# A change to a kernel

A Trainium2 kernel in Tile for eight cores. Each change is traced through the code before it is run; then its result is given, and at the end why.

## The inputs

From the reference program:

~~~python
D_MODEL = 2048
BATCH = 1
SEQ = 512
DEPTH = 2
CONV_CH = 1024
CONV_GROUPS = 8
CONV_K = 31
MLA_HEADS = 8
QK_NOPE = 128
QK_ROPE = 64
V_HEAD = 128
Q_RANK = 512
KV_RANK = 512
ROPE_BASE = 10000.0
Q_BLOCK = 128
MLA_WIDTH = MLA_HEADS * V_HEAD
HGRN_HEADS = 16
HGRN_EXPAND = 128
HGRN_FDIM = HGRN_HEADS * HGRN_EXPAND
HGRN_HEAD_V = D_MODEL // HGRN_HEADS
HGRN_CHUNK = 64
EPS = 1e-6
N_EVEN = (DEPTH + 1) // 2
N_ODD = DEPTH // 2
EVEN_MIX = CONV_CH + MLA_WIDTH
EVEN_IN = 3 * CONV_CH + Q_RANK + KV_RANK + QK_ROPE + MLA_WIDTH
ODD_IN = 2 * HGRN_FDIM + 2 * D_MODEL
kernel_name = "hybrid_conv_mla_hgrn2_gated"
_drawn_inputs = setup_float32
def setup_float32(seed: int = 0) -> dict:
    key = jax.random.key(0)
    ks = jax.random.split(key, 18)
    def nrm(k, shape, scale):
        return jax.random.normal(k, shape, jnp.float32) * scale
    def gain(k, shape):
        return 1.0 + 0.02 * jax.random.normal(k, shape, jnp.float32)
    return {
        "x": nrm(ks[0], (BATCH, SEQ, D_MODEL), 1.0),
        "ev_norm_g": gain(ks[1], (N_EVEN, D_MODEL)),
        "ev_w_in": nrm(ks[2], (N_EVEN, D_MODEL, EVEN_IN), D_MODEL ** -0.5),
        "conv_w": nrm(ks[3], (N_EVEN, CONV_K, CONV_CH), CONV_K ** -0.5),
        "conv_b": nrm(ks[4], (N_EVEN, CONV_CH), 0.02),
        "conv_ln_g": gain(ks[5], (N_EVEN, CONV_CH)),
        "conv_ln_b": nrm(ks[6], (N_EVEN, CONV_CH), 0.02),
        "mla_q_norm_g": gain(ks[7], (N_EVEN, Q_RANK)),
        "mla_w_uq": nrm(ks[8], (N_EVEN, Q_RANK, MLA_HEADS, QK_NOPE + QK_ROPE), Q_RANK ** -0.5),
        "mla_kv_norm_g": gain(ks[9], (N_EVEN, KV_RANK)),
        "mla_w_ukv": nrm(ks[10], (N_EVEN, KV_RANK, MLA_HEADS, QK_NOPE + V_HEAD), KV_RANK ** -0.5),
        "ev_w_out": nrm(ks[11], (N_EVEN, EVEN_MIX, D_MODEL), EVEN_MIX ** -0.5),
        "od_norm_g": gain(ks[12], (N_ODD, D_MODEL)),
        "od_w_in": nrm(ks[13], (N_ODD, D_MODEL, ODD_IN), D_MODEL ** -0.5),
        "hgrn_lb_logits": nrm(ks[14], (DEPTH, HGRN_FDIM), 0.5),
        "hgrn_norm_g": gain(ks[15], (N_ODD, HGRN_HEAD_V)),
        "od_w_out": nrm(ks[16], (N_ODD, D_MODEL, D_MODEL), D_MODEL ** -0.5),
        "final_norm_g": gain(ks[17], (D_MODEL,)),
    }
def setup_float32(seed=0):
    import zlib
    import numpy as np
    out = dict(_drawn_inputs(seed))
    spreads = {}
    factors = {'ev_norm_g': 4.98,
     'conv_b': 12.136,
     'conv_ln_g': 27.148,
     'conv_ln_b': 27.199,
     'mla_q_norm_g': 8.0,
     'mla_kv_norm_g': 8.0,
     'od_norm_g': 8.511,
     'hgrn_norm_g': 37.979,
     'final_norm_g': 7.983}
    for name, (base, spread) in spreads.items():
        noise = np.random.default_rng([zlib.crc32(name.encode()), seed]).standard_normal(out[name].shape)
        drawn = base * np.exp(spread * noise) if base else spread * noise
        out[name] = __import__('jax').numpy.asarray(drawn.astype(out[name].dtype))
    for name, factor in factors.items():
        out[name] = (out[name] * factor).astype(out[name].dtype)
    return out
def setup_inputs():
    return {k: jnp.asarray(v).astype(jnp.bfloat16) for k, v in setup_float32(0).items()}
~~~

## The kernel

This version passes the check below. Parts that the changes do not touch are left out, as marked.

~~~python
from contextlib import ExitStack
import numpy as np
from concourse import mybir
import concourse.bass as bass
F32 = mybir.dt.float32
BF = mybir.dt.bfloat16
U16 = mybir.dt.uint16
F16 = mybir.dt.float16
ALU = mybir.AluOpType
ACT = mybir.ActivationFunctionType
AX = mybir.AxisListType
R8 = ("core_a", "core_b", "hbm")
GROUP = [list(range(8))]
EPS = 1e-6
def input_shard_spec():
    return {
        "conv_w": (None, None, R8),
        "conv_b": (None, R8),
        "conv_ln_g": (None, R8),
        "conv_ln_b": (None, R8),
        "mla_w_uq": (None, None, R8, None),
        "mla_w_ukv": (None, None, R8, None),
# ... lines 23 to 28 left out
def _consts():
# ... lines 30 to 34 left out
    dup = (p[:, None] % 64 == p[None, :] % 64).astype(np.float32)
    bfc = np.concatenate([ident, neg, dup], axis=1)
    inv = 1.0 / (10000.0 ** (np.arange(0, 64, 2, dtype=np.float32) / np.float32(64)))
    ang = np.arange(512, dtype=np.float32)[None, :] * inv.astype(np.float32)[:, None]
    cs = np.concatenate([np.cos(ang), np.cos(ang), -np.sin(ang), np.sin(ang)], axis=0)
    pair = (p[:, None] // 2 == p[None, :] // 2).astype(np.float32)
    perm = (p[None, :] == (p[:, None] % 2) * 64 + p[:, None] // 2).astype(np.float32)
    own = []
    for r in range(8):
        own += [cs[:, r * 64:(r + 1) * 64], np.tile(np.arange(8)[None, :] == r, (128, 1))]
    f32c = np.concatenate([cs, pair] + own, axis=1).astype(np.float32)
    f16c = np.concatenate([ident, ones, center, perm], axis=1)
    s, t = p[:, None], p[None, :]
    masks = [(s == t)]
    for h in (1, 2, 4, 8, 16):
        masks.append((s // (2 * h) == t // (2 * h)) & ((s // h) % 2 == 0) & ((t // h) % 2 == 1))
    mk = np.concatenate([m.astype(np.float32) for m in masks], axis=1)
    return bfc, f32c, f16c, mk
def kernel(tc, ins, outs):
    nc = tc.nc
    V, S, G, T = nc.vector, nc.scalar, nc.gpsimd, nc.tensor
# ... lines 56 to 64 left out
    W_od = ins["od_w_in"][0]
    pid = nc.sync.partition_id()
    with tc.sbuf_pool(name="pp", bufs=1) as P, tc.psum_pool(name="ps", bufs=1) as PS, ExitStack() as es:
        es1 = ExitStack()
        P1 = es1.enter_context(tc.sbuf_pool(name="p1", bufs=1))
        K = es1.enter_context(tc.sbuf_pool(name="k1", bufs=2))
        def pmm(name="mm"):
            return PS.tile([128, 512], F32, name=name, tag="mm", bufs=6)
        def ptp(name="tp", dt=BF):
            return PS.tile([128, 512 if dt == F32 else 1024], dt, name=name, tag="tp", bufs=2)
        mhalf = P.tile([128, 1], F32, name="mhalf")
        G.memset(mhalf[:], -0.5)
        def rpow(ap):
            G.tensor_tensor(ap, ap, mhalf[:].to_broadcast(list(ap.shape)), op=ALU.pow)
        turn = [0]
        def bcast(src, mine, name):
            turn[0] += 1
            with tc.collective(replica_groups=GROUP, shared_outs=[src[:]], sems=1, stream=turn[0]) as cc:
                inc = cc.remote_dma_broadcast_einops(src[:], mine[:], remote_sem=cc.sems[0], repeat="R p f -> S p R f")
                cc.wait_inc(cc.sems[0], inc, acquire=[src[:]])
        bfc = P.tile([128, 384], BF, name="bfc")
        f32c = P.tile([128, 512], F32, name="f32c")
        dupf = P.tile([128, 128], F32, name="dupf")
        f16c = P.tile([128, 512], F16, name="f16c")
        ident, neg, dup = (bfc[:, i * 128:(i + 1) * 128] for i in range(3))
        cs = f32c[:]
        identh, onesh, centerh, permh = (f16c[:, i * 128:(i + 1) * 128] for i in range(4))
        rows = P1.tile([128, 128], BF, name="rows")
        rowg = P1.tile([16, 128], BF, name="rowg")
        xh = P1.tile([128, 1024], BF, name="xh")
        wA = [P1.tile([128, 16, 128], BF, name=f"wA{i}") for i in range(5)]
        def loadA(i, off):
            nc.sync.dma_start(out=wA[i][:], in_=W_in[:, bass.ds(pid * 128 + off, 128)].rearrange("(k p) c -> p k c", p=128))
        nc.sync.dma_start(out=xh[:], in_=x[bass.ds(pid * 64, 64), :].rearrange("t (h c) -> (t h) c", h=2))
        nc.scalar.dma_start(out=dupf[:], in_=f32c_d[:, 512:640])
        nc.scalar.dma_start(out=f16c[:], in_=f16c_d[:])
        nc.scalar.dma_start(out=rowg[:], in_=ins["ev_norm_g"][:, :].rearrange("o (k c) -> (o k) c", c=128))
        nc.scalar.dma_start(out=bfc[:], in_=bfc_d[:])
        csx = P1.tile([128, 72], F32, name="csx")
        def loadA_part(i, off, p0, p1):
            for h in range(2):
                nc.sync.dma_start(out=wA[i][:, h * 8 + 2 * p0:h * 8 + 2 * p1, :],
                                  in_=W_in[bass.ds(h * 1024 + p0 * 256, (p1 - p0) * 256), bass.ds(pid * 128 + off, 128)].rearrange("(k p) c -> p k c", p=128))
        loadA(0, 3072)
        loadA_part(1, 0, 0, 2)
        nc.sync.dma_start(out=csx[:], in_=f32c_d[:, bass.ds(pid * 72 + 640, 72)])
        man = ExitStack()
        ET = mybir.EngineType
        man.enter_context(tc.manual_schedule(engines={ET.PE, ET.Activation, ET.DVE, ET.SP}))
        kbs = [[P.tile([128, 512], BF, name=f"kbs{h}{i}") for i in range(7)] for h in range(2)]
        qbs = [[P.tile([128, 512], BF, name=f"qbs{h}{i}") for i in range(7)] for h in range(2)]
        Adiag = [P.tile([128, 512], BF, name=f"Adiag{h}") for h in range(2)]
        ss0 = P.tile([128, 4], F32, name="ss0")
        junk = P1.tile([128, 1024], BF, name="junk")
        S.activation(junk[:, 0:768], xh[:, 0:768], ACT.Square, accum_out=ss0[:, 0:1])
        V.tensor_tensor(junk[:, 768:1024], xh[:, 768:1024], xh[:, 768:1024], op=ALU.mult)
        V.tensor_reduce(ss0[:, 2:3], junk[:, 768:1024], axis=AX.X, op=ALU.add)
        vec_src = [
            (0, 31, ins["conv_w"][0]),
# ... lines 124 to 128 left out
        ]
        for n_, (o, n, src) in enumerate(vec_src):
            nc.scalar.dma_start(out=rows[o:o + n, :], in_=src)
        rowb = P1.tile([7, 128], BF, name="rowb")
        vec_srcb = [
# ... lines 134 to 139 left out
        T.matmul(pst[:, 0:1], lhsT=dupf[:], rhs=ss0[:, 0:1], start=False, stop=True)
        V.tensor_scalar(ss0[:, 1:2], pst[:, 0:1], 1.0 / 2048, EPS, op0=ALU.mult, op1=ALU.add)
        rpow(ss0[:, 1:2])
        dg0 = P1.tile([128, 128], F16, name="dg0")
# ... lines 144 to 146 left out
        g_ev = P.tile([128, 16], F32, name="g_ev")
        V.tensor_copy(g_ev[:], vpg[:, 0:16])
        mineH = [P1.tile([128, 256], F16, name=f"mineH{p}") for p in range(4)]
        evH = [P1.tile([128, 8, 256], F16, name=f"evH{p}") for p in range(4)]
# ... lines 151 to 159 left out
        for _ in range(5):
            T.matmul(warm[:], lhsT=xh[:, 0:128], rhs=xh[:, 0:512], start=True, stop=True)
        with tc.collective(replica_groups=GROUP, shared_outs=[e[:] for e in evH], sems=4, stream="h") as cc:
            incs = [cc.remote_dma_broadcast_einops(evH[p][:], mineH[p][:], remote_sem=cc.sems[p], repeat="R p f -> S p R f") for p in range(4)]
            for p in range(4):
                cc.wait_inc(cc.sems[p], incs[p], acquire=[evH[p][:]])
        V.tensor_copy(wA[1][0:1, 4, 0:1], mineH[3][0:1, 0:1])
        V.tensor_copy(wA[1][0:1, 12, 0:1], mineH[3][0:1, 0:1])
        loadA_part(1, 0, 2, 4)
        for n_, (o, n, src) in enumerate(vec_srcb):
            nc.sync.dma_start(out=rowb[o:o + n, :], in_=src)
        loadA(2, 1024)
        wkp = P1.tile([128, 16, 64], BF, name="wkp")
        nc.sync.dma_start(out=wkp[:], in_=W_in[:, 4096:4160].rearrange("(k p) c -> p k c", p=128))
        loadA(4, 2048)
        wuq = P1.tile([128, 4, 192], BF, name="wuq")
        nc.sync.dma_start(out=wuq[:], in_=ins["mla_w_uq"][0, :, 0, :].rearrange("(k p) c -> p k c", p=128))
        wukv = P1.tile([128, 4, 256], BF, name="wukv")
        nc.sync.dma_start(out=wukv[:], in_=ins["mla_w_ukv"][0, :, 0, :].rearrange("(k p) c -> p k c", p=128))
        nc.sync.dma_start(out=f32c[:], in_=f32c_d[:, 0:512])
        xr = P.tile([128, 4, 256], BF, name="xr")
        wo1 = P.tile([128, 16, 256], BF, name="wo1")
        mk = P.tile([128, 6, 128], U16, name="mk")
        wB = [P.tile([128, 16, 256], BF, name=f"wB{i}") for i in range(4)]
        def srcB(off):
            return W_od[:, bass.ds(pid * 256 + off, 256)].rearrange("(k p) c -> p k c", p=128)
        def paced(first, after, dst, src):
            V.tensor_copy(first, after)
            nc.sync.dma_start(out=dst, in_=src)
        KORD = [(p, jj, h) for p in range(4) for jj in range(2) for h in range(2)]
        def kidx(p, jj, h):
            return h * 8 + 2 * p + jj
        def put_ss(dst, src, n):
            V.tensor_copy(dst[:, 0:n], src)
            V.tensor_tensor(dst[:, n:2 * n], src, dst[:, 0:n], op=ALU.subtract)
        def get_ss(dst, src):
            V.tensor_reduce(dst, src.rearrange("p r (c b) -> p b r c", c=2), axis=AX.XY, op=ALU.add)
        for t_ in kbs[0] + qbs[0] + kbs[1] + qbs[1] + Adiag:
            V.tensor_copy(t_[0:1, 0:1], mineH[3][0:1, 0:1])
            G.memset(t_[:], 0.0)
        def gemmA(i, part=range(16), ps=None):
            ps = ps or pmm(f"psA{i}")
            for n_ in part:
                p, jj, h = KORD[n_]
                T.matmul(ps[:].rearrange("p (r t) -> p r t", r=8), lhsT=wA[i][:, kidx(p, jj, h), :],
                         rhs=evH[p][:, :, (jj * 2 + h) * 64:(jj * 2 + h + 1) * 64], start=(n_ == 0), stop=(n_ == 15))
            return ps
        LW = 512 + 64 + 8
        mineL = P1.tile([128, LW], F16, name="mineL")
# ... lines 209 to 214 left out
        vec = P.tile([128, 64], F32, name="vec")
        V.tensor_copy(vec[:, 0:42], vps[:, 0:42])
        NT = 21
        cwh = P.tile([128, 31], F32, name="cwh")
        cw, cb, lng, lnb = vec[:, 0:31], vec[:, 31:32], vec[:, 32:33], vec[:, 33:34]
        g_od, ghn = vec[:, 42:44], vec[:, 48:49]
        gl = P.tile([128, 9], F32, name="gl")
        V.tensor_tensor(gl[:, 1:9], vec[:, 34:42], csx[:, 64:72], op=ALU.mult)
        V.tensor_reduce(gl[:, 0:1], gl[:, 1:9], axis=AX.X, op=ALU.add)
        gemmA(0, range(8, 16), ps)
        sqL = K.tile([128, 512], BF, name="sqL", bufs=1)
        S.activation(sqL[:], ps[:], ACT.Square)
        V.tensor_scalar(mineL[:, 0:512], ps[:], gl[:, 0:1], None, op0=ALU.mult)
        gemmA(1, range(8, 16), ps_v)
        pss = pmm("pssL")
        for b in range(4):
            T.matmul(pss[:, b:b + 1], lhsT=sqL[:, b * 128:(b + 1) * 128], rhs=onesh[:, 0:1], start=True, stop=True)
        der = P.tile([128, 48], F32, name="der")
        lng2, lnb2, lbm1, oml = der[:, 31:32], der[:, 32:33], der[:, 34:36], der[:, 42:44]
        V.tensor_scalar(der[:, 31:33], vec[:, 32:34], 0.5, None, op0=ALU.mult)
        V.tensor_scalar(der[:, 40:42], vec[:, 32:34], 0.25, None, op0=ALU.mult)
        diags = P1.tile([128, NT, 128], BF, name="diags")
        def tap(j):
            V.tensor_scalar(diags[:, j, :], ident, cw[:, j:j + 1], 0.5, op0=ALU.mult, op1=ALU.mult)
        V.tensor_scalar(cwh[:], cw, 0.5, None, op0=ALU.mult)
        u = P1.tile([128, 544], F16, name="u")
        V.memset(u[:, 0:32], 0.0)
        for j in range(16):
            tap(j)
        put_ss(mineL[:, 576:584], pss[:, 0:4], 4)
        wkr = P1.tile([128, 16, 128], BF, name="wkr")
        V.tensor_copy(wkr[:, :, 0:64], wkp[:])
        V.tensor_copy(wkr[:, :, 64:96], wkp[:, :, 32:64])
        V.tensor_copy(wkr[:, :, 96:128], wkp[:, :, 0:32])
        ps_g = gemmA(2)
        ops = {}
        def op(name):
            def reg(f):
                ops[name] = f
                return f
            return reg
        D = {}
        kp0 = P1.tile([128, 64], BF, name="kp0")
        evL = P1.tile([128, 8, LW], F16, name="evL")
        @op("Mpk")
        def _():
            D["pk"] = pk = pmm("pk")
            for n_, (p, jj, h) in enumerate(KORD):
                T.matmul(pk[:, 0:64], lhsT=wkr[:, kidx(p, jj, h), :], rhs=mineH[p][:, (jj * 2 + h) * 64:(jj * 2 + h + 1) * 64], start=(n_ == 0), stop=(n_ == 15))
        @op("Mvpb")
        def _():
            D["vpb"] = ptp("vpb")
            T.transpose(D["vpb"][:, 0:7], rowb[:], ident[0:7, 0:7])
        @op("Mkp0")
        def _():
            V.tensor_tensor(kp0[:], D["pk"][:, 0:64], csx[:, 0:64], op=ALU.mult)
        @op("Mdupm")
        def _():
            T.matmul(pss[:, 64:128], lhsT=dup, rhs=kp0[:], start=True, stop=True)
        @op("MmLc")
        def _():
            S.copy(mineL[:, 512:576], pss[:, 64:128])
            bcast(evL, mineL, "evL")
        @op("MpcA")
        def _():
            paced(wA[3][0:1, 0, 0:1], mineL[0:1, 575:576], wA[3][:], W_in[:, bass.ds(pid * 128 + 4160, 128)].rearrange("(k p) c -> p k c", p=128))
            nc.sync.dma_start(out=xr[:], in_=x[:, bass.ds(pid * 256, 256)].rearrange("(b p) c -> p b c", p=128))
            nc.sync.dma_start(out=wo1[:], in_=ins["ev_w_out"][0].rearrange("(k p) c -> p k c", p=128))
            nc.sync.dma_start(out=mk[:], in_=mk_d[:].rearrange("p (m c) -> p m c", m=6))
            nc.sync.dma_start(out=wB[1][:], in_=srcB(2048))
            nc.sync.dma_start(out=wB[0][:], in_=srcB(0))
        @op("Mtg")
        def _():
            D["tg"] = K.tile([128, 512], F32, name="tg", tag="tg", bufs=1)
            S.activation(D["tg"][:], ps_g[:], ACT.Tanh, scale=0.5)
        @op("Mu")
        def _():
            V.scalar_tensor_tensor(u[:, 32:544], D["tg"][:], 1.0, ps_v[:], op0=ALU.add, op1=ALU.mult)
        @op("MdgA")
        def _():
            for j in range(16, NT):
                tap(j)
        acc = P1.tile([128, 512], F32, name="acc")
        def tapD(j):
            @op(f"Mtap{j - NT}")
            def _():
                us = u[:, 2 + j:2 + j + 512]
                if j == NT:
                    V.tensor_scalar(acc[:], us, cwh[:, j:j + 1], None, op0=ALU.mult)
                else:
                    V.scalar_tensor_tensor(acc[:], us, cwh[:, j:j + 1], acc[:], op0=ALU.mult, op1=ALU.add)
# ... lines 306 to 308 left out
        def _():
            D["y"] = ps_y = pmm("ps_y")
            for j in range(NT):
                T.matmul(ps_y[:], lhsT=diags[:, j, :], rhs=u[:, 2 + j:2 + j + 512], start=(j == 0), stop=(j == NT - 1))
        yb = K.tile([128, 512], F16, name="yb", bufs=1)
        @op("Myb")
        def _():
            V.scalar_tensor_tensor(yb[:], D["y"][:], cb, acc[:], op0=ALU.add, op1=ALU.add)
        @op("Mvc")
        def _():
            V.tensor_copy(vec[:, 42:49], D["vpb"][:, 0:7])
        @op("Mlb1")
        def _():
            V.tensor_tensor(der[:, 36:38], vec[:, 44:46], vec[:, 46:48], op=ALU.subtract)
        @op("Mlb2")
        def _():
            S.activation(der[:, 38:40], der[:, 36:38], ACT.Tanh, scale=0.5)
        @op("Mlb3")
        def _():
            V.tensor_scalar(lbm1, der[:, 38:40], 1.0, -0.5, op0=ALU.add, op1=ALU.mult)
            V.tensor_scalar(oml, der[:, 38:40], 1.0, 0.5, op0=ALU.add, op1=ALU.mult)
        saz = P1.tile([128, 512], F32, name="saz")
        @op("Maz0")
        def _():
            D["z"] = gemmA(4, range(2))
        @op("Maz1")
        def _():
            gemmA(4, range(2, 16), D["z"])
        @op("Mtzz")
        def _():
            D["tz"] = K.tile([128, 512], F32, name="tz", bufs=1)
            S.activation(D["tz"][:], D["z"][:], ACT.Tanh, scale=0.5)
        @op("Msaz")
        def _():
            V.scalar_tensor_tensor(saz[:], D["tz"][:], 1.0, D["z"][:], op0=ALU.add, op1=ALU.mult)
        @op("Mpc0")
        def _():
            D["c"] = [pmm("ps_c0")]
            for b in range(2):
                T.matmul(D["c"][0][:, b * 128:(b + 1) * 128], lhsT=yb[:, b * 128:(b + 1) * 128], rhs=centerh, start=True, stop=True)
        @op("Mpc1")
        def _():
            D["c"].append(pmm("ps_c1"))
            for b in range(2):
                T.matmul(D["c"][1][:, b * 128:(b + 1) * 128], lhsT=yb[:, (b + 2) * 128:(b + 3) * 128], rhs=centerh, start=True, stop=True)
        ln_sb = K.tile([128, 512], F16, name="ln_sb", bufs=1)
        ln_ss = K.tile([128, 8], F32, name="ln_ss", bufs=1)
        @op("Msq")
        def _():
            jk = K.tile([128, 128], BF, name="ln_jk", bufs=1)
            for c in range(4):
                S.activation(jk[:], D["c"][c // 2][:, (c % 2) * 128:(c % 2 + 1) * 128], ACT.Square, accum_out=ln_ss[:, c:c + 1])
            G.tensor_scalar(ln_ss[:, 4:8], ln_ss[:, 0:4], 1.0 / 128, EPS, op0=ALU.mult, op1=ALU.add)
            rpow(ln_ss[:, 4:8])
        @op("Mlsb")
        def _():
            for a in (1, 0):
                V.tensor_copy(ln_sb[:, a * 256:(a + 1) * 256], D["c"][a][:, 0:256])
        @op("Mdgl")
        def _():
            D["ldg"] = []
            for c in range(4):
                dg = K.tile([128, 128], F16, name="dgl", bufs=4)
                V.tensor_scalar(dg[:], identh, ln_ss[:, 4 + c:5 + c], None, op0=ALU.mult)
                D["ldg"].append(dg)
        @op("Mlnn")
        def _():
            D["yn"] = o = pmm("ln_n")
            for c in range(4):
                T.matmul(o[:, c * 128:(c + 1) * 128], lhsT=ln_sb[:, c * 128:(c + 1) * 128], rhs=D["ldg"][c][:], start=True, stop=True)
        y2 = K.tile([128, 512], F32, name="y2", bufs=1)
        ty = K.tile([128, 512], F32, name="ty", bufs=1)
        mineA = P1.tile([128, 512], BF, name="mineA")
        evA = P.tile([128, 8, 512], BF, name="evA")
        @op("My2")
        def _():
            S.activation(y2[:], D["yn"][:], ACT.Identity, scale=der[:, 40:41], bias=der[:, 41:42])
        @op("Mty")
        def _():
            S.activation(ty[:], D["yn"][:], ACT.Tanh, scale=lng2, bias=lnb2)
        @op("Ms1")
        def _():
            D["s1"] = K.tile([128, 512], F32, name="s1", tag="tg", bufs=1)
            V.tensor_tensor(D["s1"][:], y2[:], saz[:], op=ALU.mult)
        @op("MmA")
        def _():
            V.scalar_tensor_tensor(mineA[:], ty[:], 1.0, D["s1"][:], op0=ALU.add, op1=ALU.mult)
            bcast(evA, mineA, "evA")
        wrot = P1.tile([128, 4, 128], BF, name="wrot")
        ssl = P.tile([128, 2, 4], F32, name="ssl")
        rk = P.tile([128, 4], F32, name="rk")
        rq = P.tile([128, 4], F32, name="rq")
        rkb = P.tile([128, 512], F32, name="rkb")
        kpT = P1.tile([128, 512], F16, name="kpT")
        qT = P1.tile([128, 512], F16, name="qT")
        qpT = P1.tile([128, 512], F16, name="qpT")
        kT = P1.tile([128, 512], F16, name="kT")
        vM = P1.tile([128, 4, 128], F16, name="vM")
        @op("Mwrot")
        def _():
            V.tensor_copy(wrot[:, :, 0:64], wuq[:, :, 128:192])
            V.tensor_copy(wrot[:, :, 64:96], wuq[:, :, 160:192])
            V.tensor_copy(wrot[:, :, 96:128], wuq[:, :, 128:160])
        @op("Mssl")
        def _():
            get_ss(ssl[:, 1, :], evL[:, 4:8, 576:584])
            get_ss(ssl[:, 0, :], evL[:, 0:4, 576:584])
            G.tensor_scalar(rk[:], ssl[:, 1, :], 1.0 / 512, EPS, op0=ALU.mult, op1=ALU.add)
            rpow(rk[:])
            G.tensor_scalar(rq[:], ssl[:, 0, :], 192.0 / 512, 192 * EPS, op0=ALU.mult, op1=ALU.add)
            rpow(rq[:])
        @op("MkpT")
        def _():
            V.tensor_copy(kpT[:].rearrange("p (r t) -> p r t", r=8), evL[:, :, 512:576])
        @op("Mdgk")
        def _():
            D["dgk"] = []
            for b in range(4):
                dg = K.tile([128, 128], F16, name="dgk", bufs=4)
                V.tensor_scalar(dg[:], identh, rk[:, b:b + 1], None, op0=ALU.mult)
                D["dgk"].append(dg)
        @op("Mrkps")
        def _():
            D["rkps"] = pmm("rk_ps")
            for b in range(4):
                T.matmul(D["rkps"][:, b * 128:(b + 1) * 128], lhsT=onesh, rhs=D["dgk"][b][:], start=True, stop=True)
        @op("Mrkbc")
        def _():
            S.copy(rkb[:], D["rkps"][:])
        def projT(w, slot0):
            ps = pmm("pproj")
            for k in range(4):
                T.matmul(ps[:], lhsT=w(k), rhs=evL[:, slot0 + k, 0:512], start=(k == 0), stop=(k == 3))
            return ps
        @op("MkTp")
        def _():
            D["kTp"] = projT(lambda k: wukv[:, k, 0:128], 4)
        @op("MkT")
        def _():
            V.tensor_tensor(kT[:], D["kTp"][:], rkb[:], op=ALU.mult)
        @op("Mpq")
        def _():
            D["pq"] = projT(lambda k: wuq[:, k, 0:128], 0)
        @op("MqT")
        def _():
            S.copy(qT[:], D["pq"][:])
        @op("Mpqp")
        def _():
            D["pqp"] = projT(lambda k: wrot[:, k, :], 0)
        @op("MqpT")
        def _():
            V.tensor_tensor(qpT[:], D["pqp"][:], cs, op=ALU.mult)
        @op("Mpsv")
        def _():
            D["psv"] = psv = pmm("psv")
            for b in range(4):
                for k in range(4):
                    T.matmul(psv[:, b * 128:(b + 1) * 128], lhsT=evL[:, 4 + k, b * 128:(b + 1) * 128], rhs=wukv[:, k, 128:256], start=(k == 0), stop=(k == 3))
        @op("MvM")
        def _():
            for i in range(4):
                S.activation(vM[:, i, :], D["psv"][:, i * 128:(i + 1) * 128], ACT.Copy, scale=rk[:, i:i + 1])
        sbz = P1.tile([128, 512], F32, name="sbz")
        mineB = [P.tile([128, 256], BF, name=f"mineB{h}") for h in range(2)]
        evB = [P.tile([128, 8, 256], BF, name=f"evB{h}", tag=f"evB{h}") for h in range(2)]
        mxs = [K.tile([128, 4], F32, name=f"mx{i}", bufs=1) for i in range(4)]
        pes = [K.tile([128, 512], F16, name=f"pe{i}", bufs=1) for i in range(4)]
        pTs = {}
        def attn(i):
# ... lines 478 to 481 left out
            def _():
                D["sc", i] = ps = pmm("ps_s")
                T.matmul(ps[:, 0:n], lhsT=qT[:, tok], rhs=kT[:, 0:n], start=True, stop=False)
                T.matmul(ps[:, 0:n], lhsT=qpT[:, tok], rhs=kpT[:, 0:n], start=False, stop=False)
                T.matmul(ps[:, i * 128:n], lhsT=ident, rhs=neg, start=False, stop=True)
            @op(f"Mmx{i}")
            def _():
                V.reduce_max(mx[:, 0:1], D["sc", i][:, 0:n], axis=AX.X)
                V.tensor_scalar(mx[:, 1:2], mx[:, 0:1], rq[:, i:i + 1], -1.0, op0=ALU.mult, op1=ALU.mult)
            @op(f"Me{i}")
            def _():
                S.activation(pe[:, 0:n], D["sc", i][:, 0:n], ACT.Exp, scale=rq[:, i:i + 1], bias=mx[:, 1:2], accum_out=mx[:, 2:3])
            @op(f"Msn{i}")
            def _():
                V.reciprocal(mx[:, 3:4], mx[:, 2:3])
                V.tensor_scalar(pe[:, 0:n], pe[:, 0:n], mx[:, 3:4], None, op0=ALU.mult)
            @op(f"Mpt{i}")
            def _():
                D["pt", i] = tp = ptp("tpP", F16)
                for j in range(i + 1):
                    T.transpose(tp[:, j * 128:(j + 1) * 128], pe[:, j * 128:(j + 1) * 128], identh)
            @op(f"MpT{i}")
            def _():
                pTs[i] = K.tile([128, n], F16, name=f"pT{i}", bufs=1)
                (S.copy if i % 2 == 0 else V.tensor_copy)(pTs[i][:], D["pt", i][:, 0:n])
            @op(f"Mpv{i}")
            def _():
                h = i // 2
                if ("o", h) not in D:
                    D["o", h] = pmm("ps_o")
                for j in range(i + 1):
                    T.matmul(D["o", h][:, (i % 2) * 128:(i % 2 + 1) * 128], lhsT=vM[:, j, :], rhs=pTs[i][:, j * 128:(j + 1) * 128], start=(j == 0), stop=(j == i))
        for i in range(4):
            attn(i)
        def bz(a):
            cols = slice(a * 256, (a + 1) * 256)
            def mm(part):
                for n_ in part:
                    p, jj, h = KORD[n_]
                    T.matmul(D["bz", a][:, 0:256].rearrange("p (r t) -> p r t", r=4), lhsT=wA[3][:, kidx(p, jj, h), :],
                             rhs=evH[p][:, 4 * a:4 * a + 4, (jj * 2 + h) * 64:(jj * 2 + h + 1) * 64], start=(n_ == 0), stop=(n_ == 15))
            @op(f"Mbz{a}a")
            def _():
                D["bz", a] = pmm(f"ps_bz{a}")
                mm(range(8))
            @op(f"Mbz{a}b")
            def _():
                mm(range(8, 16))
            @op(f"Mtz{a}")
            def _():
                D["tb", a] = K.tile([128, 256], F32, name=f"tb{a}", bufs=1)
                S.activation(D["tb", a][:], D["bz", a][:, 0:256], ACT.Tanh, scale=0.5)
            @op(f"Msbz{a}")
            def _():
                V.scalar_tensor_tensor(sbz[:, cols], D["tb", a][:], 1.0, D["bz", a][:, 0:256], op0=ALU.add, op1=ALU.mult)
            @op(f"MmB{a}")
            def _():
                V.scalar_tensor_tensor(mineB[a][:], D["o", a][:, 0:256], 0.5, sbz[:, cols], op0=ALU.mult, op1=ALU.mult)
                bcast(evB[a], mineB[a], f"evB{a}")
        bz(0)
        bz(1)
        dum = P.tile([128, 2], F32, name="dum")
        @op("MdumA")
        def _():
            S.activation(dum[:, 0:1], ty[:, 0:1], ACT.Sigmoid, scale=0.0)
        m1 = [[P.tile([128, 256 + 4 * m], BF, name=f"m1_{h}{m}") for m in range(2)] for h in range(2)]
        sq1 = [P.tile([128, 512], BF, name=f"sq1{h}") for h in range(2)]
        px = {}
        def xhalf(h):
            def mm(m, ks):
                for k in ks:
                    rhs = evA[:, k, h * 256:(h + 1) * 256] if k < 8 else evB[h][:, k - 8, :]
                    T.matmul(px[h, m][:, 0:256], lhsT=wo1[:, k, m * 128:(m + 1) * 128], rhs=rhs, start=False, stop=(k == 15), skip_group_check=True)
            def group(m):
                @op(f"Mxr{h}{m}")
                def _():
                    px[h, m] = pmm(f"ps_x{m}")
                    for b in range(2):
                        T.matmul(px[h, m][:, b * 128:(b + 1) * 128], lhsT=xr[:, h * 2 + b, m * 128:(m + 1) * 128], rhs=ident, start=(b == 0), stop=False, skip_group_check=True)
                @op(f"Mlo{h}{m}")
                def _():
                    mm(m, range(8))
                @op(f"Mhi{h}{m}")
                def _():
                    mm(m, range(8, 16))
                @op(f"Mxm{h}{m}")
                def _():
                    V.tensor_scalar(m1[h][m][:, 0:256], px[h, m][:, 0:256], g_od[:, m:m + 1], None, op0=ALU.mult)
                @op(f"Mxq{h}{m}")
                def _():
                    S.activation(sq1[h][:, m * 256:(m + 1) * 256], px[h, m][:, 0:256], ACT.Square)
            group(0)
            group(1)
            @op(f"Mss{h}")
            def _():
                D["ss", h] = ps = pmm("pss1")
                for b in range(2):
                    for m in range(2):
                        T.matmul(ps[:, b:b + 1], lhsT=sq1[h][:, m * 256 + b * 128:m * 256 + (b + 1) * 128], rhs=onesh[:, 0:1], start=(m == 0), stop=(m == 1))
            @op(f"Mpss{h}")
            def _():
                put_ss(m1[h][1][:, 256:260], D["ss", h][:, 0:2], 2)
            for m in range(2):
                ops[f"Mex{h}{m}"] = lambda m=m: bcast(ev1[h][m], m1[h][m], f"ev1_{h}{m}")
            @op(f"Mkeep{h}")
            def _():
                for m in range(2):
                    S.copy(x1b[h][:, m * 256:(m + 1) * 256], px[h, m][:, 0:256])
# ... lines 590 to 613 left out
        PP = P
        P = es.enter_context(tc.sbuf_pool(name="p2", bufs=1, reuse_waits="tile"))
        K = es.enter_context(tc.sbuf_pool(name="k2", bufs=2, reuse_waits="tile"))
        man.enter_context(tc.manual_schedule(engines={ET.PE, ET.Activation, ET.DVE, ET.SP}))
        x1b = [P.tile([128, 512], BF, name=f"x1b{h}") for h in range(2)]
        ev1 = [[P.tile([128, 8, 256 + 4 * m], BF, name=f"ev1_{h}{m}") for m in range(2)] for h in range(2)]
        def v4(ap, d):
            return ap.rearrange("p (n d) -> p n d", d=d)
        def hv(ap):
            return ap.rearrange("p (a t) -> p a t", a=2)
        wo2 = P.tile([128, 16, 256], BF, name="wo2")
        gfin = P.tile([128, 256], BF, name="gfin")
        vtok = P.tile([128, 4, 256], BF, name="vtok")
        A128 = [P.tile([128, 256], BF, name=f"A128_{h}") for h in range(2)]
        A256 = P.tile([128, 2, 2, 256], BF, name="A256")
        K256 = P.tile([128, 512], BF, name="K256")
        Q256 = P.tile([128, 512], BF, name="Q256")
        st = [dict(), dict()]
        @op("Wlate")
        def _():
            paced(wB[2][0:1, 0, 0:1], m1[1][1][0:1, 259:260], wB[2][:], srcB(4096))
            nc.sync.dma_start(out=wB[3][:], in_=srcB(6144))
            nc.sync.dma_start(out=wo2[:], in_=ins["od_w_out"][0].rearrange("(k p) c -> p k c", p=128))
            nc.sync.dma_start(out=gfin[:], in_=ins["final_norm_g"][:].partition_broadcast(128))
        def rb2(h):
            return st[h]["rb"][:].unsqueeze(1).to_broadcast([128, 2, 256])
        def dbl(buf, w, right, mul):
            b = v4(buf, 2 * w)
            sl = slice(w, 2 * w) if right else slice(0, w)
            V.tensor_tensor(b[:, :, sl], b[:, :, sl], mul.unsqueeze(2).to_broadcast([128, 512 // (2 * w), w]), op=ALU.mult)
        epst = P.tile([128, 1], F32, name="epst")
        G.memset(epst[:], EPS)
        m2 = [P.tile([128, 256], BF, name=f"m2_{i}") for i in range(4)]
        ev2 = [PP.tile([128, 8, 256], BF, name=f"ev2_{i}", tag=f"evB{i}") for i in range(2)]
        ev2 += [P.tile([128, 8, 256], BF, name=f"ev2_{i}") for i in range(2, 4)]
        def half(h):
            d = st[h]
            lv = lambda w: w.bit_length() - 2
            @op(f"st{h}")
            def _():
                ssx = P.tile([128, 2], F32, name=f"ssx{h}")
                get_ss(ssx[:], ev1[h][1][:, :, 256:260])
                d["r"] = r = P.tile([128, 2], F32, name=f"r1_{h}")
                G.tensor_scalar(r[:], ssx[:], 1.0 / 2048, EPS, op0=ALU.mult, op1=ALU.add)
                rpow(r[:])
                d["ep"] = P.tile([128, 2], F32, name=f"ep{h}")
                G.tensor_scalar(d["ep"][:], ssx[:], EPS / 2048, EPS * EPS, op0=ALU.mult, op1=ALU.add)
            @op(f"dg{h}")
            def _():
                d["dgs"] = []
                for b in range(2):
                    dg = K.tile([128, 128], F16, name="dg", bufs=4)
                    V.tensor_scalar(dg[:], identh, d["r"][:, b:b + 1], None, op0=ALU.mult)
                    d["dgs"].append(dg)
            @op(f"row{h}")
            def _():
                d["rps"] = pmm("r_ps")
                for b in range(2):
                    T.matmul(d["rps"][:, b * 128:(b + 1) * 128], lhsT=onesh, rhs=d["dgs"][b][:], start=True, stop=True)
            @op(f"rb{h}")
            def _():
                d["rb"] = P.tile([128, 256], F32, name=f"r1_bc{h}")
                S.copy(d["rb"][:], d["rps"][:, 0:256])
            def gemmB(c, sec):
                @op(f"{c}{h}a")
                def _():
                    d[c] = pmm(f"psB{sec}")
                    mm(0)
                @op(f"{c}{h}b")
                def _():
                    mm(1)
                def mm(m):
                    for hd in range(2):
                        for r in range(8):
                            T.matmul(d[c][:, hd * 256:(hd + 1) * 256], lhsT=wB[sec][:, r * 2 + m, hd * 128:(hd + 1) * 128],
                                     rhs=ev1[h][m][:, r, 0:256], start=(m == 0 and hd == 0 and r == 0), stop=(m == 1 and r == 7), skip_group_check=True)
            gemmB("f", 1)
            gemmB("q", 0)
            @op(f"xf{h}")
            def _():
                d["xf"] = K.tile([128, 512], F32, name="xf", bufs=1)
                V.tensor_tensor(hv(d["xf"][:]), hv(d["f"][:]), rb2(h), op=ALU.mult)
            @op(f"kg{h}")
            def _():
                d["KG"] = K.tile([128, 512], F32, name="KG", bufs=2)
                S.activation(d["KG"][:], d["xf"][:], ACT.Sigmoid, scale=-1.0)
            @op(f"f1{h}")
            def _():
                f1 = K.tile([128, 512], F32, name="f1", bufs=2)
                for hd in range(2):
                    S.activation(f1[:, hd * 256:(hd + 1) * 256], d["KG"][:, hd * 256:(hd + 1) * 256], ACT.Identity, scale=lbm1[:, hd:hd + 1], bias=1.0)
                d["tot"] = {1: f1}
            @op(f"kl{h}")
            def _():
                d["kl"] = K.tile([128, 512], BF, name="kl0", bufs=2)
                S.copy(d["kl"][:], d["KG"][:])
            @op(f"QF{h}")
            def _():
                d["QF"] = K.tile([128, 512], F32, name="QF", bufs=2)
                for hd in range(2):
                    cols = slice(hd * 256, (hd + 1) * 256)
                    V.scalar_tensor_tensor(d["QF"][:, cols], d["q"][:, cols], oml[:, hd:hd + 1], d["tot"][1][:, cols], op0=ALU.mult, op1=ALU.mult)
            @op(f"ql1{h}")
            def _():
                d["ql1"] = K.tile([128, 512], BF, name="ql1", bufs=2)
                S.copy(d["ql1"][:], d["QF"][:])
            @op(f"ql0{h}")
            def _():
                d["ql0"] = K.tile([128, 512], BF, name="ql0", bufs=2)
                for hd in range(2):
                    cols = slice(hd * 256, (hd + 1) * 256)
                    S.activation(d["ql0"][:, cols], d["q"][:, cols], ACT.Copy, scale=oml[:, hd:hd + 1])
            def tots(w):
                return d["tot"][w][:].rearrange("p (n d) -> p n d", d=2)
            def levels(w):
                @op(f"t{h}_{w}")
                def _():
                    tv = tots(w // 2)
                    d["tot"][w] = K.tile([128, 512 // w], F32, name=f"tot{w}", bufs=2)
                    V.tensor_tensor(d["tot"][w][:], tv[:, :, 0], tv[:, :, 1], op=ALU.mult)
                @op(f"K{h}_{w}")
                def _():
                    dbl(d["KG"][:], w // 2, False, tots(w // 2)[:, :, 1])
                @op(f"kb{h}_{w}")
                def _():
                    if w == 256:
                        S.copy(K256[:], d["KG"][:])
                    else:
                        S.copy(v4(kbs[h][lv(w)][:], 2 * w)[:, :, 0:w], v4(d["KG"][:], 2 * w)[:, :, 0:w])
                @op(f"Q{h}_{w}")
                def _():
                    dbl(d["QF"][:], w // 2, True, tots(w // 2)[:, :, 0])
                @op(f"qb{h}_{w}")
                def _():
                    if w == 256:
                        S.copy(Q256[:], d["QF"][:])
                    else:
                        S.copy(v4(qbs[h][lv(w)][:], 2 * w)[:, :, w:2 * w], v4(d["QF"][:], 2 * w)[:, :, w:2 * w])
# ... lines 752 to 755 left out
                def _():
                    kl = d["kl"] if w < 2 else kbs[h][lv(w)]
                    ql = d[f"ql{w}"] if w < 2 else qbs[h][lv(w)]
                    d["L", w] = ps = pmm("ps_A")
                    for c in range(4):
                        if w == 64:
                            T.matmul(ps[0:64, c * 64:(c + 1) * 64], lhsT=kl[:, c * 128:c * 128 + 64], rhs=ql[:, c * 128 + 64:(c + 1) * 128], start=True, stop=True)
                        else:
                            T.matmul(ps[:, c * 128:(c + 1) * 128], lhsT=kl[:, c * 128:(c + 1) * 128], rhs=ql[:, c * 128:(c + 1) * 128], start=True, stop=True)
                @op(f"T{h}_{w}")
                def _():
                    A4, p4 = v4(Adiag[h][:], 128), v4(d["L", w][:], 128)
                    if w <= 16:
                        V.copy_predicated(A4, mk[:, w.bit_length(), :].unsqueeze(1).to_broadcast([128, 4, 128]), p4)
                    elif w == 64:
                        S.copy(A4[0:64, :, 64:128], d["L", w][0:64, 0:256].rearrange("p (c t) -> p c t", c=4))
                    else:
                        for o in range(0, 128, 2 * w):
                            S.copy(A4[o:o + w, :, o + w:o + 2 * w], p4[o:o + w, :, o + w:o + 2 * w])
# ... lines 775 to 777 left out
            def _():
                d["L128"] = pmm("ps_A128")
                for hd in range(2):
                    T.matmul(d["L128"][:, hd * 128:(hd + 1) * 128], lhsT=kbs[h][6][:, hd * 256:hd * 256 + 128], rhs=qbs[h][6][:, hd * 256 + 128:hd * 256 + 256], start=True, stop=True)
            @op(f"T{h}_128")
            def _():
                S.copy(A128[h][:], d["L128"][:, 0:256])
            def blocks(b):
                i = h * 2 + b
                @op(f"i{h}{b}")
                def _():
                    d["i", b] = ps = pmm("ps_i")
                    for m in range(2):
                        for r in range(8):
                            T.matmul(ps[:, 0:256], lhsT=ev1[h][m][:, r, b * 128:(b + 1) * 128], rhs=wB[2][:, r * 2 + m, :],
                                     start=(m == 0 and r == 0), stop=(m == 1 and r == 7))
                @op(f"v{h}{b}")
                def _():
                    S.activation(vtok[:, i, :], d["i", b][:, 0:256], ACT.Copy, scale=d["r"][:, b:b + 1])
                @op(f"g{h}{b}")
                def _():
                    d["g", b] = ps = pmm("ps_g")
                    for m in range(2):
                        for r in range(8):
                            T.matmul(ps[:, 0:256], lhsT=ev1[h][m][:, r, b * 128:(b + 1) * 128], rhs=wB[3][:, r * 2 + m, :],
                                     start=(m == 0 and r == 0), stop=(m == 1 and r == 7))
                @op(f"sg{h}{b}")
                def _():
                    d["gt", b] = K.tile([128, 256], F32, name="gate", bufs=4)
                    S.activation(d["gt", b][:], d["g", b][:, 0:256], ACT.Sigmoid, scale=d["r"][:, b:b + 1])
                @op(f"gt{h}{b}")
                def _():
                    V.scalar_tensor_tensor(d["gt", b][:], d["g", b][:, 0:256], d["r"][:, b:b + 1], d["gt", b][:], op0=ALU.mult, op1=ALU.mult)
                @op(f"o{h}{b}")
                def _():
                    d["o", b] = ps = pmm("ps_oh")
                    for hd in range(2):
                        vs = slice(hd * 128, (hd + 1) * 128)
                        terms = []
                        if h == 1:
                            for s_ in range(2):
                                terms.append((A256[:, hd, s_, b * 128:(b + 1) * 128], vtok[:, s_, vs]))
                        if b == 1:
                            terms.append((A128[h][:, hd * 128:(hd + 1) * 128], vtok[:, h * 2, vs]))
                        terms.append((Adiag[h][:, hd * 256 + b * 128:hd * 256 + (b + 1) * 128], vtok[:, i, vs]))
                        for n_, (l_, r_) in enumerate(terms):
                            T.matmul(ps[:, vs], lhsT=l_, rhs=r_, start=(n_ == 0), stop=(n_ == len(terms) - 1))
                @op(f"s{h}{b}")
                def _():
                    d["so", b] = so = K.tile([128, 4], F32, name="so", bufs=4)
                    jk = K.tile([128, 128], BF, name="jo", bufs=2)
                    for hd in range(2):
                        S.activation(jk[:], d["o", b][:, hd * 128:(hd + 1) * 128], ACT.Square, accum_out=so[:, hd:hd + 1])
                    G.tensor_scalar(so[:, 2:4], so[:, 0:2], 1.0 / 128, d["ep"][:, b:b + 1], op0=ALU.mult, op1=ALU.add)
                    rpow(so[:, 2:4])
                @op(f"on{h}{b}")
                def _():
                    d["on", b] = on = K.tile([128, 256], BF, name="on", bufs=4)
                    for hd in range(2):
                        vs = slice(hd * 128, (hd + 1) * 128)
                        V.scalar_tensor_tensor(on[:, vs], d["o", b][:, vs], d["so", b][:, 2 + hd:3 + hd], d["gt", b][:, vs], op0=ALU.mult, op1=ALU.mult)
                @op(f"tr{h}{b}")
                def _():
                    d["tr", b] = tp = ptp("tpo")
                    for hd in range(2):
                        T.transpose(tp[:, hd * 128:(hd + 1) * 128], d["on", b][:, hd * 128:(hd + 1) * 128], ident)
                @op(f"m{h}{b}")
                def _():
                    V.tensor_scalar(m2[i][:], d["tr", b][:, 0:256], ghn, None, op0=ALU.mult)
                    bcast(ev2[i], m2[i], f"ev2_{i}")
# ... lines 848 to 851 left out
        def far(hd):
            @op(f"L256{hd}")
            def _():
                st[0]["L256", hd] = ps = pmm("ps_A256")
                for s_ in range(2):
                    T.matmul(ps[:, s_ * 256:(s_ + 1) * 256], lhsT=K256[:, hd * 256 + s_ * 128:hd * 256 + (s_ + 1) * 128], rhs=Q256[:, hd * 256:(hd + 1) * 256], start=True, stop=True)
            @op(f"A256{hd}")
            def _():
                S.copy(A256[:, hd, :, :], st[0]["L256", hd][:].rearrange("p (s t) -> p s t", s=2))
        far(0)
        far(1)
        FW = 256 + 2
        def final(i):
            h, b = i // 2, i % 2
            d = st[h]
            @op(f"p{i}")
            def _():
                d["p", b] = ps = pmm("ps_f")
                for m in range(2):
                    T.matmul(ps[:, m * 128:(m + 1) * 128], lhsT=x1b[h][:, m * 256 + b * 128:m * 256 + (b + 1) * 128], rhs=ident, start=(m == 0), stop=False, skip_group_check=True)
                for k in range(16):
                    T.matmul(ps[:, 0:256], lhsT=ev2[i][:, k // 2, (k % 2) * 128:(k % 2 + 1) * 128], rhs=wo2[:, k, :], start=False, stop=(k == 15), skip_group_check=True)
            @op(f"jf{i}")
            def _():
                jf = K.tile([128, 256], BF, name="jf")
                d["sf", b] = K.tile([128, 1], F32, name="sf", bufs=4)
                S.activation(jf[:], d["p", b][:, 0:256], ACT.Square, accum_out=d["sf", b][:])
            @op(f"mf{i}")
            def _():
                d["mf", b] = P.tile([128, FW], BF, name=f"mf{i}")
                V.tensor_tensor(d["mf", b][:, 0:256], d["p", b][:, 0:256], gfin[:], op=ALU.mult)
            @op(f"ms{i}")
            def _():
                put_ss(d["mf", b][:, 256:258], d["sf", b][:], 1)
                d["ef", b] = P.tile([128, 8, FW], BF, name=f"ef{i}")
                bcast(d["ef", b], d["mf", b], f"ef{i}")
            @op(f"fa{i}")
            def _():
                d["rf", b] = K.tile([128, 2], F32, name="rf", bufs=4)
                get_ss(d["rf", b][:, 0:1], d["ef", b][:, :, 256:258])
            @op(f"fb{i}")
            def _():
                rf = d["rf", b]
                S.activation(rf[:, 1:2], rf[:, 0:1], ACT.Sqrt, scale=1.0 / 2048, bias=epst[:])
            @op(f"fc{i}")
            def _():
                rf = d["rf", b]
                V.reciprocal(rf[:, 0:1], rf[:, 1:2])
                of = K.tile([128, 8, 256], BF, name="of", bufs=2)
                V.tensor_scalar(of[:], d["ef", b][:, :, 0:256], rf[:, 0:1], None, op0=ALU.mult)
                nc.sync.dma_start(out=out[i * 128:(i + 1) * 128, :].rearrange("p (r c) -> p r c", r=8), in_=of[:])
        for i in range(4):
            final(i)
        @op("dumS")
        def _():
            S.activation(dum[:, 1:2], st[1]["gt", 1][:, 0:1], ACT.Sqrt, scale=0.0, bias=epst[:])
        for n_ in order[cut + 1:]:
# ... lines 909 to 911 left out
~~~

## The check

Each version is built for the chip and then run in the instruction-level simulator with its race detector on. The run must end, and the outputs must be finite and agree with the reference within bounds. A version can fail by a data race, a semaphore race, a deadlock, NaN or inf, wrong values, a read of memory that it has not written, or a refusal by the build. The simulator fills memory that was never written with NaN and refuses most reads of bytes that still belong to an earlier tile. Tile gives a tile its slot at its first write; tiles of one tag take their slots in the order in which the code first writes them, while other ready work may be reordered; a deadlock over slots is found when the kernel is built. The race detector takes semaphore waits and drains, with what follows from them, as order. Queue order serves between TensorE's matmuls and transposes, except in the row-tile case below; on another engine it does not order a compute instruction's write after an earlier compute instruction's read, whatever the distance. It also counts as data races, when nothing orders them, two engines on one PSUM bank and 32-partition quadrant, reads included; two matmuls from different row tiles of one tiling mode into one bank and quadrant; and two Pool instructions in which different Q7 cores both read or both write the same 16 partitions, the cores being counted from each operand's start partition. A wait on an engine's compute instruction covers its earlier compute instructions. Most reads of SBUF or PSUM bytes last written under another tensor's name are refused, padding included.

## Change 1, to the kernel above

~~~diff
--- before.py
+++ after.py
@@ -80,7 +80,7 @@
         def bcast(src, mine, name):
             turn[0] += 1
             with tc.collective(replica_groups=GROUP, shared_outs=[src[:]], sems=1, stream=turn[0]) as cc:
-                inc = cc.remote_dma_broadcast_einops(src[:], mine[:], remote_sem=cc.sems[0], repeat="R p f -> S p R f")
+                inc = cc.remote_dma_broadcast_einops(src[:].bitcast(U16), mine[:].bitcast(U16), remote_sem=cc.sems[0], repeat="R p f -> S p R f")
                 cc.wait_inc(cc.sems[0], inc, acquire=[src[:]])
         bfc = P.tile([128, 384], BF, name="bfc")
         f32c = P.tile([128, 512], F32, name="f32c")
@@ -189,11 +189,13 @@
         KORD = [(p, jj, h) for p in range(4) for jj in range(2) for h in range(2)]
         def kidx(p, jj, h):
             return h * 8 + 2 * p + jj
-        def put_ss(dst, src, n):
-            V.tensor_copy(dst[:, 0:n], src)
-            V.tensor_tensor(dst[:, n:2 * n], src, dst[:, 0:n], op=ALU.subtract)
-        def get_ss(dst, src):
-            V.tensor_reduce(dst, src.rearrange("p r (c b) -> p b r c", c=2), axis=AX.XY, op=ALU.add)
+        def f32_cols(t, c, n):
+            v = t[:].bitcast(F32)
+            return v[:, c // 2:c // 2 + n] if len(v.shape) == 2 else v[:, :, c // 2:c // 2 + n]
+        def put_ss(t, c, src, n):
+            V.tensor_copy(f32_cols(t, c, n), src)
+        def get_ss(dst, t, c, n, lo=0, hi=8):
+            V.tensor_reduce(dst, f32_cols(t, c, n)[:, lo:hi, :].rearrange("p r b -> p b r"), axis=AX.X, op=ALU.add)
         for t_ in kbs[0] + qbs[0] + kbs[1] + qbs[1] + Adiag:
             V.tensor_copy(t_[0:1, 0:1], mineH[3][0:1, 0:1])
             G.memset(t_[:], 0.0)
@@ -241,7 +243,7 @@
         V.memset(u[:, 0:32], 0.0)
         for j in range(16):
             tap(j)
-        put_ss(mineL[:, 576:584], pss[:, 0:4], 4)
+        put_ss(mineL, 576, pss[:, 0:4], 4)
         wkr = P1.tile([128, 16, 128], BF, name="wkr")
         V.tensor_copy(wkr[:, :, 0:64], wkp[:])
         V.tensor_copy(wkr[:, :, 64:96], wkp[:, :, 32:64])
@@ -411,8 +413,8 @@
             V.tensor_copy(wrot[:, :, 96:128], wuq[:, :, 128:160])
         @op("Mssl")
         def _():
-            get_ss(ssl[:, 1, :], evL[:, 4:8, 576:584])
-            get_ss(ssl[:, 0, :], evL[:, 0:4, 576:584])
+            get_ss(ssl[:, 1, :], evL, 576, 4, 4, 8)
+            get_ss(ssl[:, 0, :], evL, 576, 4, 0, 4)
             G.tensor_scalar(rk[:], ssl[:, 1, :], 1.0 / 512, EPS, op0=ALU.mult, op1=ALU.add)
             rpow(rk[:])
             G.tensor_scalar(rq[:], ssl[:, 0, :], 192.0 / 512, 192 * EPS, op0=ALU.mult, op1=ALU.add)
@@ -580,7 +582,7 @@
                         T.matmul(ps[:, b:b + 1], lhsT=sq1[h][:, m * 256 + b * 128:m * 256 + (b + 1) * 128], rhs=onesh[:, 0:1], start=(m == 0), stop=(m == 1))
             @op(f"Mpss{h}")
             def _():
-                put_ss(m1[h][1][:, 256:260], D["ss", h][:, 0:2], 2)
+                put_ss(m1[h][1], 256, D["ss", h][:, 0:2], 2)
             for m in range(2):
                 ops[f"Mex{h}{m}"] = lambda m=m: bcast(ev1[h][m], m1[h][m], f"ev1_{h}{m}")
             @op(f"Mkeep{h}")
@@ -652,7 +654,7 @@
             @op(f"st{h}")
             def _():
                 ssx = P.tile([128, 2], F32, name=f"ssx{h}")
-                get_ss(ssx[:], ev1[h][1][:, :, 256:260])
+                get_ss(ssx[:], ev1[h][1], 256, 2)
                 d["r"] = r = P.tile([128, 2], F32, name=f"r1_{h}")
                 G.tensor_scalar(r[:], ssx[:], 1.0 / 2048, EPS, op0=ALU.mult, op1=ALU.add)
                 rpow(r[:])
@@ -867,6 +869,7 @@
             @op(f"p{i}")
             def _():
                 d["p", b] = ps = pmm("ps_f")
+                d["mf", b] = P.tile([128, FW], BF, name=f"mf{i}")
                 for m in range(2):
                     T.matmul(ps[:, m * 128:(m + 1) * 128], lhsT=x1b[h][:, m * 256 + b * 128:m * 256 + (b + 1) * 128], rhs=ident, start=(m == 0), stop=False, skip_group_check=True)
                 for k in range(16):
@@ -874,21 +877,18 @@
             @op(f"jf{i}")
             def _():
                 jf = K.tile([128, 256], BF, name="jf")
-                d["sf", b] = K.tile([128, 1], F32, name="sf", bufs=4)
-                S.activation(jf[:], d["p", b][:, 0:256], ACT.Square, accum_out=d["sf", b][:])
+                S.activation(jf[:], d["p", b][:, 0:256], ACT.Square, accum_out=f32_cols(d["mf", b], 256, 1))
             @op(f"mf{i}")
             def _():
-                d["mf", b] = P.tile([128, FW], BF, name=f"mf{i}")
                 V.tensor_tensor(d["mf", b][:, 0:256], d["p", b][:, 0:256], gfin[:], op=ALU.mult)
             @op(f"ms{i}")
             def _():
-                put_ss(d["mf", b][:, 256:258], d["sf", b][:], 1)
                 d["ef", b] = P.tile([128, 8, FW], BF, name=f"ef{i}")
                 bcast(d["ef", b], d["mf", b], f"ef{i}")
             @op(f"fa{i}")
             def _():
                 d["rf", b] = K.tile([128, 2], F32, name="rf", bufs=4)
-                get_ss(d["rf", b][:, 0:1], d["ef", b][:, :, 256:258])
+                get_ss(d["rf", b][:, 0:1], d["ef", b], 256, 1)
             @op(f"fb{i}")
             def _():
                 rf = d["rf", b]
@@ -897,9 +897,9 @@
             def _():
                 rf = d["rf", b]
                 V.reciprocal(rf[:, 0:1], rf[:, 1:2])
-                of = K.tile([128, 8, 256], BF, name="of", bufs=2)
-                V.tensor_scalar(of[:], d["ef", b][:, :, 0:256], rf[:, 0:1], None, op0=ALU.mult)
-                nc.sync.dma_start(out=out[i * 128:(i + 1) * 128, :].rearrange("p (r c) -> p r c", r=8), in_=of[:])
+                of = d["ef", b][:, :, 0:256]
+                V.tensor_scalar(of, of, rf[:, 0:1], None, op0=ALU.mult)
+                nc.sync.dma_start(out=out[i * 128:(i + 1) * 128, :].rearrange("p (r c) -> p r c", r=8), in_=of)
         for i in range(4):
             final(i)
         @op("dumS")
~~~

### Trace

1. The diff, hunk by hunk.
- `bcast`: the DMA operands become `src[:].bitcast(U16)` and `mine[:].bitcast(U16)`; `shared_outs` and `acquire` keep `src[:]`. Touches evL, evA, evB, ev1, ev2, ef.
- `put_ss` and `get_ss` are rewritten over `f32_cols`, an F32 view of a 2-byte tile.
- `put_ss(mineL, 576, pss[:, 0:4], 4)`.
- `Mssl`: two `get_ss` on evL, ranks 4:8 and 0:4.
- `Mpss`: `put_ss(m1[h][1], 256, ..., 2)`.
- `st{h}`: `get_ss(ssx[:], ev1[h][1], 256, 2)`.
- `p{i}`: the `mf{i}` tile() call moves here.
- `jf{i}`: tile `sf` goes; `accum_out` lands in `mf{i}`. `ms{i}` loses `put_ss`; `fa{i}` reads the view of `ef{i}`.
- `fc{i}`: tile `of` goes; the scale is done in place in `ef{i}`, and the output DMA reads from there.

2. Do the F32 views cover the same bytes as the old slices?
- mineL: LW = 584 F16, 1168 bytes, 292 words. c // 2 = 288, n = 4: words 288:292, bytes 1152 to 1168, the old columns 576:584.
- `m1[h][1]`: 260 BF, 520 bytes, 130 words. Words 128:130, bytes 512 to 520.
- `mf{i}`: FW = 258, 516 bytes, 129 words. Word 128, bytes 512 to 516.
All three end exactly at the row's end, so no access leaves its tile.

3. Alignment. The Trainium skill, "SBUF — State Buffer", states that an operand must start at a multiple of its element size, 4 bytes for fp32. The offsets 1152 and 512 are multiples of 4. The rank strides in the gathered tiles are 1168 (evL), 520 (`ev1[h][1]`) and 516 (`ef`) bytes: 292, 130 and 129 words, all whole. With `lo` = 4 on evL the start is 4 × 1168 + 1152 = 5824 = 4 × 1456. `f32_cols` is never called on `m1[h][0]` or `ev1[h][0]`. Every new operand is aligned.

4. Shapes of `get_ss`. The evL view is [128, 8, 4]; `[:, 4:8, :]` gives [128, 4, 4]; "p r b -> p b r" puts ranks innermost; `AX.X` leaves [128, 4], the shape of `ssl[:, 1, :]`. Ranks 4:8 still feed `rk` and 0:4 feed `rq`. For ev1 it is [128, 2, 8] to [128, 2] = `ssx`; for `ef` it is [128, 1, 8] to [128, 1] = `rf[:, 0:1]`. The old form summed a high part and a residual over ranks; the new one sums the full fp32 value, in fp32 out, which is the same quantity with less rounding.

5. Can raw fp32 halves turn up as NaN? The low 16 bits of an fp32 sum are arbitrary mantissa. As F16, exponent all ones occurs in 1 of 32 patterns; as BF in 1 of 256. With 128 × 4 words in mineL such patterns are certain to occur. Each 2-byte reader of those tiles is therefore listed.
- The broadcasts move them as U16 on both sides, so there is no cast and no float reading.
- evL readers: `evL[:, slot0 + k, 0:512]`, `evL[:, 4 + k, b * 128:(b + 1) * 128]` (b = 3 ends at 512), `evL[:, :, 512:576]`. None of these 2-byte reads passes column 575; `get_ss` reads 576:584 as F32.
- `MpcA` reads `mineL[0:1, 575:576]`, written by `S.copy(mineL[:, 512:576], ...)`, an ordinary value.
- ev1 readers as BF: `[:, r, 0:256]` and `[:, r, b * 128:(b + 1) * 128]`, up to column 255.
- `Wlate` reads `m1[1][1][0:1, 259:260]` as BF. Column 259 is bytes 518 to 520, the upper half of word 129: sign, exponent and top mantissa of a finite positive sum of squares, a finite BF number. It lands in `wB[2][0:1, 0, 0:1]`, which the DMA of `wB[2][:]` then overwrites.
- `ef` as BF is read only at `[:, :, 0:256]`.
No 2-byte float read touches a low half.

6. Who writes the sent bytes before each broadcast? mineL: 0:512 by `V.tensor_scalar`, 512:576 by `S.copy`, 576:584 by the new single `tensor_copy`; all 1168 bytes. `m1[h][1]`: 0:256 by `Mxm`, 256:260 by `Mpss`. `mf{i}`: 0:256 by `mf{i}`, 256:258 by the accumulator output of `jf{i}`. The bitcast view is an access pattern on the same tile, so the writer's name matches the reader's. The op order lists are left out. The old `ms{i}` read `d["sf", b]`, created in `jf{i}`, and `d["mf", b]`, created in `mf{i}`, so both ops come before `ms{i}`; the broadcast thus follows both writes in code order and gets its read-after-write waits from Tile.

7. The moved tile() call. `jf{i}` and `mf{i}` both read `d["p", b]`, so `p{i}` precedes them and `d["mf", b]` exists in time. The key is per half (`d = st[h]`) and per b, so i = 0..3 give four distinct entries. Each `mf{i}` has its own name in a one-buffer pool; the slot comes at the first write, now the earlier of `jf{i}` and `mf{i}`. No tag is shared, so no slot cycle can form.

8. Removed waits. The old chain was ScalarE `jf` to VectorE `put_ss` to broadcast. Now the broadcast depends on ScalarE directly through bytes 512 to 516 and on VectorE through bytes 0 to 512. The two writes are disjoint SBUF bytes. Both engines still read bank `ps_f`; those lines are unchanged in their PSUM operand, and Tile serializes same-bank pairs of two engines within a tensor. `accum_out` is an fp32 [128, 1] SBUF operand, the same kind as `ss0[:, 0:1]`.

9. In-place `fc{i}`: does the write into `ef{i}` race?
- With the remote writes: `cc.wait_inc(cc.sems[0], inc, acquire=[src[:]])` waits for the full increment of this collective's own semaphore, and later accesses to `ef{i}` depend on the acquire. Each `ef{i}` is broadcast into once (`stream=turn[0]` is new per call), so no peer writes it again.
- With outgoing reads: peers are fed from `mf{i}`, not from `ef{i}`.
- With `fa{i}`: it reads word 128 of each rank, disjoint from columns 0:256; it also leads through `fb{i}` and `V.reciprocal` to the scalar `rf[:, 0:1]` that the write needs.
- Within the instruction: the Trainium skill, "VectorE: DVE Perf Modes", warns about an output that partially overlaps its input in the two-port modes. Here input and output are the identical pattern, each element read and written at one address by one port, so nothing is read after being overwritten.
The write is ordered on every side.

10. The output DMA. `in_` is [128, 8, 256] BF with a rank step of 258 elements; runs are 512 contiguous bytes, and the last ends at 7 × 516 + 512 = 4124 of 4128 bytes. Partitions come from dim 0 only. The destination "p (r c) -> p r c" is [128, 8, 256], same dtype. It reads what `V.tensor_scalar` wrote, a tracked dependency. Dropping `of` removes the two-slot reuse waits, and nothing rewrites `ef{i}` afterwards. SBUF use falls by the `of` and `sf` slots.

11. Weighing. No fault was found on the printed lines. The riskiest new access is the in-place write into `ef{i}`, a shared output of a collective; `cc.wait_inc(..., acquire=[src[:]])` closes it. Next is the U16 view given to the broadcast while `shared_outs` keeps the BF or F16 view of the same bytes; the Trainium skill does not say how the collective builder matches them, which leaves some chance of a refusal. The version is expected to pass.

Verdict before the run: it passes the check (chance of passing: 80 in 100).

### Result

The version passed the check.

## Why change 1 passed

A near version produced NaN or inf:

~~~text
concourse.bass_interp.WorkerFailure: Worker process crashed during simulation: 1 (exit code 1), 2 (exit code 1), 3 (exit code 1), 4 (exit code 1), 5 (exit code 1), 6 (exit code 1), 7 (exit code 1), 8 (exit code 1)
Worker 1 raised bass_rust.NonfiniteError: mineL_311 has 12 nan elements, 0.01605308219178082%
(The other workers' errors are in this exception's `raised`, and on stderr.)
~~~

From that version to this one:

~~~diff
--- before.py
+++ after.py
@@ -81,5 +81,5 @@
             turn[0] += 1
             with tc.collective(replica_groups=GROUP, shared_outs=[src[:]], sems=1, stream=turn[0]) as cc:
-                inc = cc.remote_dma_broadcast_einops(src[:], mine[:], remote_sem=cc.sems[0], repeat="R p f -> S p R f")
+                inc = cc.remote_dma_broadcast_einops(src[:].bitcast(U16), mine[:].bitcast(U16), remote_sem=cc.sems[0], repeat="R p f -> S p R f")
                 cc.wait_inc(cc.sems[0], inc, acquire=[src[:]])
         bfc = P.tile([128, 384], BF, name="bfc")
~~~

The weak spot is the change of format. `put_ss` now stores raw fp32 words in 2-byte tiles: `V.tensor_copy(f32_cols(t, c, n), src)` fills columns 576:584 of the F16 tile mineL. The low half of each word is arbitrary mantissa. Read as F16, 2046 of the 65536 patterns are NaN, about 16 expected among the 128 × 4 = 512 low halves.

The near version passed `mine[:]` to the broadcast as F16, and the run stopped with "mineL_311 has 12 nan elements, 0.01605308219178082%". 12 of 128 × 584 = 74752 elements is that percentage, so the whole F16 tile was examined. The message does not name the instruction; the run points to the broadcast of mineL, since the broadcast call is the only line that differs and the only printed access that reads mineL whole.

The rule comes from the message: the simulator refuses NaN patterns in the source of such a broadcast when it is viewed as float, even though it is only copied. `src[:].bitcast(U16), mine[:].bitcast(U16)` moves the same bytes as integers. The float readers of evL stop at column 575, and `get_ss` reads the words back as F32.

On a chip, a copy between equal dtypes involves no cast, so the bytes would likely arrive intact in either version (not run).

The trace in hindsight. Step 5 decided it: it saw that low halves form NaN patterns, listed the readers, and closed the broadcast with "move them as U16 on both sides", the line the near version lacks. One statement in step 9 is false as worded: `cc.wait_inc` does not itself wait. It only declares the count, and this core's later reads and writes of the buffer in `acquire=` wait for it. The step's conclusion, that the write into `ef{i}` follows the remote writes, still holds.

Step 11 ranked the in-place write into `ef{i}` as the riskiest access; the near run points to the U16 view instead. The result settles step 11's doubt: the builder accepts U16 operands beside `shared_outs=[src[:]]`.

Steps 6 and 7 inferred the op order from tile creation, since the order lists are left out. Step 8 assumed that `accum_out` accepts a bitcast view; the pass confirms it in the simulator.

To carry over. When a change packs fp32 words into an F16 or BF tile through `bitcast`, list every access that still views those columns as a 2-byte float, broadcasts of the whole tile included. The low halves form NaN patterns, and the simulator stops when the transfer reads them as a 2-byte float; an integer view avoids that.
